# A change to a kernel

A Trainium2 kernel in raw Bass. Each change is traced through the code before it is run; then its result is given, and at the end why.

## The inputs

From the reference program:

~~~python
D_MODEL = 1024
BATCH = 1
SEQ = 256
DEPTH = 2
GRID_W = 64
N_MEM = 256
EPS = 1e-6
POOL_WIDTH = D_MODEL // 2
POOL_GROUPS = 4
POOL_GROUP_W = POOL_WIDTH // POOL_GROUPS
POOL_WINDOWS = (2, 4, 8, 16)
MLA_HEADS = 8
MLA_NOPE = 64
MLA_ROPE = 32
MLA_V = 64
MLA_QK = MLA_NOPE + MLA_ROPE
Q_LORA = D_MODEL // 4
KV_LORA = D_MODEL // 8
ROPE_THETA = 10000.0
Q_BLOCK = 128
W_IN_EVEN = POOL_WIDTH + Q_LORA + KV_LORA + MLA_ROPE
MIX_EVEN = POOL_WIDTH + MLA_HEADS * MLA_V
NA_HEADS = 16
NA_HEAD_DIM = 64
NA_KH = 8
NA_KW = 16
NA_WIDTH = NA_HEADS * NA_HEAD_DIM
MEM_HEADS = 4
MEM_HEAD_DIM = D_MODEL // MEM_HEADS
D_FF = 4 * D_MODEL
N_A = DEPTH // 2
N_B = DEPTH - N_A
D_FF_2 = 2816
D_RNN = 1280
N_GATE_BLOCKS = 5
GATE_BW = D_RNN // N_GATE_BLOCKS
CONV_WIDTH = 4
LRU_C = 8.0
N_HEADS = 16
HEAD_DIM = D_MODEL // N_HEADS
DILATION_PAIRS = ((128, 1), (512, 4), (2048, 16))
N_GROUPS = len(DILATION_PAIRS)
DEEPNORM_ALPHA = float((2 * DEPTH) ** 0.25)
LN_EPS = 1e-5
NEG_INF = -1e30
def setup_inputs(seed=0):
    out = dict(first_inputs(seed))
    for name, value in second_inputs(seed + 1).items():
        if name != "x":
            out[name + "_2"] = value
    return out
def setup_inputs(seed=0):
    import zlib
    import numpy as np
    out = dict(_drawn_inputs(seed))
    spreads = {}
    factors = {'mix_norm_g': 3.968,
     'xattn_norm_g': 8.0,
     'mem_q_g': 8.0,
     'mem_tok_norm_g': 8.0,
     'mem_k_g': 8.0,
     'pool_scale': 4.604,
     'q_lora_g': 8.0,
     'kv_lora_g': 8.0,
     'mla_q_g': 8.0,
     'mla_k_g': 8.0,
     'na_q_g': 8.0,
     'na_k_g': 8.0,
     'na_rpb': 5.233,
     'rg_conv_b_2': 5.529,
     'rg_gate_b_2': 45.699}
    for name, (base, spread) in spreads.items():
        noise = np.random.default_rng([zlib.crc32(name.encode()), seed]).standard_normal(out[name].shape)
        drawn = base * np.exp(spread * noise) if base else spread * noise
        out[name] = __import__('jax').numpy.asarray(drawn.astype(out[name].dtype))
    for name, factor in factors.items():
        out[name] = (out[name] * factor).astype(out[name].dtype)
    return out
~~~

## The kernel

This version passes the check below. Parts that the changes do not touch are left out, as marked.

~~~python
from contextlib import ExitStack
import numpy as np
import concourse.bass as bass
from concourse import mybir
F32 = mybir.dt.float32
F32R = mybir.dt.float32r
ALU = mybir.AluOpType
ACT = mybir.ActivationFunctionType
AX = mybir.AxisListType
P = 128
S = 256
D = 1024
# ... lines 13 to 15 left out
MLA_HEADS, MLA_NOPE, MLA_ROPE, MLA_QK, MLA_V = 8, 64, 32, 96, 64
NA_HEADS = 16
GRID_W, GRID_H = 64, S // 64
NA_KH, NA_KW = 8, 16
# ... lines 20 to 26 left out
HEADS = 16
# ... lines 28 to 30 left out
NEG = -1e30
# ... lines 32 to 51 left out
def starts(table, col=1):
    at, out = 0, {}
    for row in table:
        out[row[0]] = at
        at += row[col]
# ... lines 57 to 66 left out
ACT0 = starts([("lat", 3), ("pool", 4), ("mla", 8), ("mem0", 4), ("ff1_00", 16), ("ff1_01", 16), ("na", 16),
               ("mem1", 4), ("ff1_10", 16), ("ff1_11", 16), ("fi00", FC), ("conv", RC), ("lru", RC // 2),
               ("fi01", FC), ("fi10", FC), ("dil", 16), ("fi11", FC)])
NORM0 = starts([("mem_k", 4), ("lat", 1)])
VEC0 = starts([("mla", 16), ("mq0", 8), ("na", 16), ("mq1", 8)])
ONCE = {"mla": 1, "mq0": 2, "na": 3, "mq1": 4}
PAIR0 = starts([("mla", 4), ("na", 4)])
HEAD0 = starts([("mla", 8), ("mem0", 4), ("na", 16), ("mem1", 4), ("dil", 16)])
BIAS0 = {"na": 0, "dil": 16}
# ... lines 76 to 81 left out
CCOL = starts(CONSTS := [("ident", 128), ("ones", 128), ("pick2", 30), ("pick1", 15), ("rot", 96), ("namask", 64),
                         ("cos", 256), ("sin", 256)])
NCONST = sum(n for _, n in CONSTS)
class Pos:
    def __init__(self, base, i=0, per=0):
        self.base, self.i, self.per = base, i, per
    def __call__(self, k=0):
        if isinstance(self.i, int):
            return self.base + k + self.i * self.per
        return self.i * self.per + (self.base + k)
    def shift(self, k):
        return Pos(self.base + k, self.i, self.per)
    def slot(self):
        return self.base % RING
    def laps(self):
        return Pos(self.base // RING + 1, self.i, self.per // RING)()
def turns(eng, n, size, first=0, last=0):
    assert n % size == 0
    g = n // size
    first, last = min(first, g), min(last, max(g - first, 0))
    mid = g - first - last
    for k in range(first):
        yield k * size, 0
    if mid >= 2:
        with eng.Fori(0, mid) as i:
            yield first * size, i
    else:
        for k in range(first, first + mid):
            yield k * size, 0
    for k in range(g - last, g):
        yield k * size, 0
def build(nc, dram, out):
    ctx = ExitStack()
    with ctx:
        def sb(name, shape, dt=F32):
            return ctx.enter_context(nc.sbuf_tensor(name, shape, dt))
        def sem(name):
            return ctx.enter_context(nc.semaphore(name))
        raw = sb("raw", [P, RING, SLOT])
        w_hi = sb("w_hi", [P, RING, SLOT], F32R)
        w_lo = sb("w_lo", [P, RING, SLOT], F32R)
        x = sb("x", [P, DC, S])
        y = sb("y", [P, DC, S])
        spare = sb("spare", [P, DC, S])
        in_hi = sb("in_hi", [P, DC, S], F32R)
        in_lo = sb("in_lo", [P, DC, S], F32R)
        act_hi = sb("act_hi", [P, FC, S], F32R)
        act_lo = sb("act_lo", [P, FC, S], F32R)
        big = sb("big", [P, 40, S])
        scr = sb("scr", [P, 2304])
        par = sb("par", [P, NPARAM])
        con = sb("con", [P, NCONST])
        tiny = sb("tiny", [P, 126])
        pt = ctx.enter_context(nc.psum_tensor("pt", [P, 8, 512], F32))
        def chunks(t, k, n):
            return t[:, k:k + n, :].rearrange("p k s -> p (k s)")
        ident = con[:, CCOL["ident"]:CCOL["ident"] + P]
        ones = con[:, CCOL["ones"]:CCOL["ones"] + P]
        def pick(name, c):
            if name == "na":
                return con[:, CCOL["pick2"] + 14 - 2 * c:CCOL["pick2"] + 30 - 2 * c]
            return con[0:MLA_QK, CCOL["pick1"] + 7 - c:CCOL["pick1"] + 15 - c]
        rot = con[0:MLA_QK, CCOL["rot"]:CCOL["rot"] + MLA_QK]
# ... lines 145 to 150 stand in the diff
        root = scr[:, 1536:1792]
        rstd = scr[:, 1792:2048]
        rcol = tiny[:, 80:82]
        cos_g = [scr[0:MLA_QK, 1024:1280], scr[0:MLA_QK, 1280:1536]]
        rot_g = [scr[0:MLA_QK, 2056:2152], scr[0:MLA_QK, 2152:2248]]
        turned_sin = [scr[0:MLA_QK, 0:512], scr[0:MLA_QK, 512:1024]]
        all_rstd = scr[0:HEADS, 2048:2304]
        a_square = scr[:, 1024:1536]
        pooled = scr[:, 0:1024]
        mean_sum = scr[:, 2048:2304]
        hroot = [scr[:, 0:512], scr[:, 512:1024]]
        act_a = [scr[:, 0:256], scr[:, 256:512]]
        act_b = [scr[:, 512:768], scr[:, 768:1024]]
        act_c = [scr[:, 1024:1280], scr[:, 1280:1536]]
        sums = [scr[:, 0:1152], scr[:, 1152:2304]]
        na_bias = [scr[:, 1024:1536], scr[:, 1536:2048]]
        na_sums = [scr[:, 0:512], scr[:, 512:1024]]
        eps, lneps = tiny[:, 0:1], tiny[:, 1:2]
        nmax = [tiny[:, 2:4], tiny[:, 4:6]]
        esum = [tiny[:, 6:8], tiny[:, 8:10]]
        rsum = [tiny[:, 10:12], tiny[:, 12:14]]
        q_rstd = tiny[:, 84:116].rearrange("p (t h) -> p t h", t=2)
        decay, minus_decay = tiny[:, 20:30], tiny[:, 116:126]
        halfb = tiny[:, 30:50]
        sp_t, sp_s, sp_q = tiny[:, 50:60], tiny[:, 60:70], tiny[:, 70:80]
        def probs(h):
            return chunks(y, 2 * (h % 2), 2)
        def probs_t(h):
            return chunks(y, 4 + 2 * (h % 2), 2)
        def lru_a(p):
            return chunks(y, 2 * p, 2) if 2 * p < DC else chunks(spare, 0, 2)
        def gain(name, k=0, n=1, rows=P):
            return par[0:rows, PCOL[name] + k:PCOL[name] + k + n]
        loaded = sem("loaded")
        mem_landed = [sem("mem_landed0"), sem("mem_landed1")]
        consts_loaded = sem("consts_loaded")
        more_loaded = sem("more_loaded")
        pool_a_landed = sem("pool_a_landed")
        dist_landed = sem("dist_landed")
        bias_landed = [sem("bias_landed0"), sem("bias_landed1")]
        raw_landed = [sem(f"raw_landed{i}") for i in range(RING)]
        hi_split = sem("hi_split")
        lo_split = sem("lo_split")
        unit_used = sem("unit_used")
        uq_done = sem("uq_done")
        ukv_done = sem("ukv_done")
        acc_free = sem("acc_free")
        in_hi_ready = sem("in_hi_ready")
        in_ready = sem("in_ready")
        act_hi_ready = sem("act_hi_ready")
        act_ready = sem("act_ready")
        sq_made = sem("sq_made")
        sq_ready = sem("sq_ready")
        stat_ready = sem("stat_ready")
        root_ready = sem("root_ready")
        rstd_ready = sem("rstd_ready")
        cols_ready = sem("cols_ready")
        const_ready = sem("const_ready")
        step0 = sem("step0")
        hsq_ready = sem("hsq_ready")
        hsum_ready = sem("hsum_ready")
        hroot_ready = sem("hroot_ready")
        head_normed = sem("head_normed")
        vec_sq = sem("vec_sq")
        vec_sum = sem("vec_sum")
        vec_root = sem("vec_root")
        vec_rstd = sem("vec_rstd")
        spread = sem("spread")
# ... lines 219 to 224 stand in the diff
        rotated = sem("rotated")
        scores_ready = sem("scores_ready")
        bias_masked = sem("bias_masked")
        biased = sem("biased")
        max_ready = sem("max_ready")
        exp_ready = sem("exp_ready")
        group_sum = sem("group_sum")
        probs_ready = sem("probs_ready")
        probs_turned = sem("probs_turned")
        turned_copied = sem("turned_copied")
        heads_out = sem("heads_out")
        tanh_ready = sem("tanh_ready")
        sq_tmp = sem("sq_tmp")
        mixed = sem("mixed")
        pool_read = sem("pool_read")
        conv0 = sem("conv0")
        conv_done = sem("conv_done")
        gelu_sq = sem("gelu_sq")
        gelu_arg = sem("gelu_arg")
        gelu_tanh = sem("gelu_tanh")
        lru_square = sem("lru_square")
        lru_b = sem("lru_b")
        gate_tanh = sem("gate_tanh")
        gated_in = sem("gated_in")
        lru_root = sem("lru_root")
        lru_out = sem("lru_out")
        first_sum = sem("first_sum")
        mean_ready = sem("mean_ready")
        centred = sem("centred")
        lnsq_ready = sem("lnsq_ready")
        var_ready = sem("var_ready")
        var_done = sem("var_done")
        ln_scaled = sem("ln_scaled")
        ln_shifted = sem("ln_shifted")
        ln_root = sem("ln_root")
        ln_out = sem("ln_out")
        dve_step = sem("dve_step")
        act_step = sem("act_step")
        pool_step = sem("pool_step")
        stored = sem("stored")
        block_ = ctx.enter_context(nc.Block())
        @block_.sync
        def _(sp):
            few = PCOL["poolw"]
            sp.dma_start(par[:, 0:few], dram["params"][:, 0:few]).then_inc(loaded, 16)
            for n in range(2):
                sp.dma_start(chunks(spare, 4 * n, 4), dram["mem"][:, 4 * n * S:4 * n * S + 4 * S]
                             ).then_inc(mem_landed[n], 16)
                if n == 0:
                    sp.dma_start(raw[:, 0, 0:WIDTH[0]], dram["mem_k"][0, :, :]).then_inc(raw_landed[0], 16)
            for name, n, width, _ in STREAM:
                size = 4 if n % 4 == 0 else n
                for k, i in turns(sp, n, size, first=1):
                    for j in range(size):
                        u = Pos(UNIT0[name] + k + j, i, size)
                        if u.base == 0:
                            continue
                        if u.base >= RING:
                            sp.wait_ge(lo_split, u(1 - RING))
                        sp.dma_start(raw[:, u.slot(), 0:width], dram[name][Pos(k + j, i, size)(), :, :]
                                     ).then_inc(raw_landed[u.slot()], 16)
                        if u.base == 1:
                            sp.dma_start(con[:, :], dram["consts"]).then_inc(consts_loaded, 16)
# ... lines 288 to 295 left out
        def _(pe):
# ... lines 297 to 300 left out
            def project(name, kc, src, wait_src=None, after=None, each=None, within=None, first_k=0, pending=0):
# ... lines 302 to 309 left out
                if upm == 1 and wait_src:
                    for kq in range(kc):
                        pe.wait_ge(*wait_src(kq))
                        w = slice(kq * P, kq * P + P)
# ... lines 314 to 326 left out
                for k, i in turns(pe, m_n, size, first=1, last=1):
                    for j in range(size):
# ... lines 329 to 335 left out
                        for h in range(upm):
                            u = Pos(u0 + (k + j) * upm + h, i, size * upm)
                            pe.wait_ge(lo_split, u(1))
                            for kk in range(kpu):
# ... lines 340 to 342 left out
                                w = slice(kk * P, kk * P + P)
# ... lines 344 to 357 left out
            def project_tokens(name, within=None):
                u0, halves = UNIT0[name], CHUNKS[name] // 2
                pe.wait_ge(acc_free, ACC0[name])
                for n in range(halves):
                    for q in range(4):
                        u = u0 + 4 * n + q
                        pe.wait_ge(lo_split, u + 1)
                        for kk in range(2):
                            k = 2 * q + kk
                            w = slice(kk * 512, kk * 512 + 512)
                            for t in range(2):
                                ts = slice(t * P, t * P + P)
# ... lines 370 to 391 left out
            def vec_sum_of(name, c):
# ... lines 393 to 395 left out
                if c < 8:
                    h, heads = {"na": (2 * c, con[:, CCOL["pick2"] + 14:CCOL["pick2"] + 16]),
                                "mla": (c, ones[0:rows, 0:1])}.get(name, (c // 2, ones[:, 0:1]))
                    n = 2 if name == "na" else 1
                    if name not in ("na", "mla") and c % 2 == 0:
                        return
                    parts = [sq] if name in ("na", "mla") else [y[:, c - 1, :], sq]
                    for t in range(2):
                        for k, part in enumerate(parts):
                            mm = nc.tensor.matmul(pt[:, 7, HEADS * t + h:HEADS * t + h + n],
# ... lines 406 to 408 left out
                else:
                    n = HEADS if name == "na" else MLA_HEADS
# ... lines 411 to 420 left out
            def spread_pair(name, i, bank):
                n, rows = (HEADS, P) if name == "na" else (MLA_HEADS, MLA_QK)
                for c in range(2):
                    at = 2 * i + c
                    if name == "na":
                        heads = heads_wide[:, at * P:at * P + P]
                    else:
                        heads = ident[0:n, at:at + 1].broadcast_to([n, rows])
# ... lines 429 to 439 left out
            def attend(name, heads, score, turn, value, first=None):
                h0 = HEAD0[name]
                for s in range(heads + 3):
                    if first:
                        first(s)
                    if s < heads:
# ... lines 446 to 449 left out
                        score(s).then_inc(scores_ready, 1)
# ... lines 451 to 462 left out
            def scores_of(q, k, parts, banks=4):
                def go(h):
                    for t in range(2):
                        for n in range(parts):
                            mm = nc.tensor.matmul(pt[:, h % banks, t * S:t * S + S], q(h, n)[:, t * P:t * P + P],
                                                  k(h, n), start=(n == 0), stop=(n == parts - 1))
                    return mm
                return go
# ... lines 471 to 477 left out
            def value_64(v, width):
                def go(h):
                    r = 64 * (h % 2)
                    for kt in range(2):
                        at = kt * width + h * 64
                        mm = nc.tensor.matmul(pt[r:r + 64, 7, 0:S], v[:, at:at + 64],
# ... lines 484 to 513 left out
            for h in range(MLA_HEADS):
# ... lines 515 to 518 left out
                for k in range(2):
                    w = slice(k * 384 + (h % 4) * 96, k * 384 + (h % 4) * 96 + 96)
# ... lines 521 to 531 left out
            for q in range(4):
                w = slice(q * P, q * P + P)
                three(pt[:, q, 0:S], w_hi[:, u % RING, w], w_lo[:, u % RING, w],
                      act_hi[:, 10, :], act_lo[:, 10, :], True, True).then_inc(ukv_done, 1)
            for t in range(2):
                ts = slice(t * P, t * P + P)
# ... lines 538 to 544 left out
            for c in range(8):
                vec_sum_of("mla", c)
            pe.wait_ge(acc_free, ACC0["out_e"])
            for g in range(8):
                if g >= 4:
                    pe.wait_ge(rotated, g - 3)
                nc.tensor.matmul(pt[0:MLA_QK, g % 4, :], rot_g[g // 4], chunks(big, 4 + 2 * g, 2)[0:MLA_QK],
                                 start=True, stop=True).then_inc(turned, 1)
            for c in range(8, 16):
                vec_sum_of("mla", c)
            pe.wait_ge(vec_rstd, ONCE["mla"])
            mla_scores = scores_of(lambda h, n: big[0:MLA_QK, 4 + h, :], lambda h, n: big[0:MLA_QK, 12 + h, :], 1)
            def mla_score(h):
                if h % 2 == 0:
                    pe.wait_ge(vec_normed, PAIR0["mla"] + h // 2 + 1)
                return mla_scores(h)
            def mla_spread(s):
                if s % 2 == 0 and s < 6:
                    if s == 4:
                        pe.wait_ge(vec_normed, PAIR0["mla"] + 2)
                    if s == 2:
                        pe.wait_ge(vec_normed, PAIR0["mla"] + 1)
                    spread_pair("mla", s // 2 + 1, 4 + (s // 2 + 1) % 2)
            spread_pair("mla", 0, 4)
            attend("mla", MLA_HEADS, mla_score, turn_full, value_64(chunks(big, 20, 4), 512), first=mla_spread)
            project("out_e", 8, acts, lambda k: (act_ready, ACT0["mla"] + (0 if k < 4 else pair(k - 4))))
            def memory_attention(l):
                project(f"mq{l}", 8, ins, from_in(f"xa{l}"), after=lambda: stats(f"xa{l}"),
                        each=sums_behind(f"mq{l}", -2, 3))
                for c in range(5, 8):
                    vec_sum_of(f"mq{l}", c)
                mem_v = chunks(big, 32, 8)
                def value(h):
                    for n in range(2):
                        for kt in range(2):
                            at = kt * 1024 + h * 256 + n * P
                            mm = nc.tensor.matmul(pt[:, 7 - 2 * (h % 2), n * S:n * S + S], mem_v[:, at:at + P],
                                                  probs_t(h)[:, kt * S:kt * S + S],
                                                  start=(kt == 0), stop=(kt == 1))
                    return mm
                scores = scores_of(lambda h, n: big[:, 2 * h + n, :], lambda h, n: big[:, 24 + 2 * h + n, :], 2)
                def score(h):
                    pe.wait_ge(q_gained, DC * l + 2 * h + 2)
                    return scores(h)
                if l == 0:
                    pe.wait_ge(head_normed, 4)
                attend(f"mem{l}", MEM_HEADS, score, turn_full, value)
                project(f"mo{l}", 8, acts, from_act(f"mem{l}", lambda k: k // 2 + 1))
            def mlp(l):
                for h in range(2):
                    project(f"ff1_{l}{h}", 8, ins, from_in(f"ff{l}") if h == 0 else None,
                            after=(lambda: stats(f"ff{l}")) if h == 0 else None)
                    project(f"ff2_{l}{h}", 16, acts, from_act(f"ff1_{l}{h}"))
            memory_attention(0)
            mlp(0)
            project("na_q", 8, ins, from_in("mix1"), after=lambda: stats("mix1"),
                    each=sums_behind("na", -2, 3))
            project("na_k", 8, ins, each=sums_behind("na", 6, 0))
            columns_of_rstd("mix1", 2)
            project_tokens("na_v", within=lambda i: [vec_sum_of("na", c) for c in ((13, 14), (15,), ())[min(i, 2)]])
            pe.wait_ge(acc_free, ACC0["na_v"] + 4)
# ... lines 606 to 617 stand in the diff
                    spread_pair("na", s // 4 + 1, 3 + s // 4)
            attend("na", NA_HEADS, na_score, turn_full, value_64(chunks(big, 16, 8), 1024), first=na_spread)
            project("out_o", 8, acts, from_act("na", pair))
            memory_attention(1)
            mlp(1)
            def square_sum(n, k):
                pe.wait_ge(lnsq_ready, DC * n + k + 1)
                return nc.tensor.matmul(pt[:, 5, 0:S], ones, spare[:, k, :], start=(k == 0), stop=(k == DC - 1))
            def into_layer_norm(name, kc, wait_src, n, first_k=0):
                m0 = ACC0[name]
                two = kc > 11
                early = 4 if two else 0
                def each(m):
                    if m.base == FIRST_MEAN - 1:
                        pe.wait_ge(first_sum, (FIRST_MEAN - 1) * (n + 1))
                        nc.tensor.matmul(pt[:, 4, 0:S], ones, mean_sum, start=True, stop=True).then_inc(mean_ready, 1)
                def within():
                    for k in range(early):
                        square_sum(n, k)
                project(name, kc, acts, wait_src, each=each, within=within if two else None, first_k=first_k)
                for k in range(early, FIRST_MEAN):
                    square_sum(n, k)
                for k in range(FIRST_MEAN, DC):
                    mm = square_sum(n, k)
                    mm = nc.tensor.matmul(pt[:, 6, 0:S], ones, y[:, k, :], start=(k == FIRST_MEAN),
                                          stop=(k == DC - 1))
                mm.then_inc(var_ready, 1)
            def swiglu(l, f, source, n):
                project(f"fi{l}{f}", 8, ins, from_in(source) if source else None)
                into_layer_norm(f"fo{l}{f}", FC, from_act(f"fi{l}{f}"), n)
            swiglu(0, 0, "b2", 0)
            project("rg_u", 8, ins, from_in("ln0"))
            u0, m0 = UNIT0["rg_gate"], ACC0["rg_gate"]
            for n in range(RC // 2):
                pe.wait_ge(lo_split, u0 + n + 1)
                pe.wait_ge(act_ready, ACT0["conv"] + 2 * n + 2)
                for q in range(4):
                    b = q + 4 * ((n + 1) % 2)
                    if n:
                        pe.wait_ge(acc_free, m0 + (4 * n + q - 7 if n > 1 else 0))
                    for k in range(2):
                        w = slice((2 * q + k) * P, (2 * q + k) * P + P)
                        mm = three(pt[:, b, 0:S], w_hi[:, (u0 + n) % RING, w], w_lo[:, (u0 + n) % RING, w],
                                   act_hi[:, 2 * n + k, :], act_lo[:, 2 * n + k, :], k == 0, k == 1)
                mm.then_inc(unit_used, 1)
            project("rg_y", 8, ins, pending=4)
            into_layer_norm("rg_out", RC, from_act("lru", lambda k: k // 2 + 1), 1, first_k=RC)
            swiglu(0, 1, "ln1", 2)
            project("kv_k", 8, ins, from_in("ln2"))
            project_tokens("kv_v")
            swiglu(1, 0, None, 3)
# ... lines 669 to 676 stand in the diff
                return mm
            def dil_turn(h):
                pr = probs(h)
                nc.tensor.transpose(pt[:, 6, 0:P], pr[:, 0:P], ident)
                nc.tensor.transpose(pt[:, 6, P:S], pr[:, P:S], ident)
                return nc.tensor.transpose(pt[:, 6, S:TRI], pr[:, S:TRI], ident)
            def dil_value(h):
                r, v = 64 * (h % 2), chunks(big, 32, 8)
                nc.tensor.matmul(pt[r:r + 64, 7, 0:S], v[:, h * 64:h * 64 + 64], probs_t(h)[:, 0:S],
                                 start=True, stop=False)
                return nc.tensor.matmul(pt[r:r + 64, 7, P:S], v[:, 1024 + h * 64:1024 + h * 64 + 64],
                                        probs_t(h)[:, S:TRI], start=False, stop=True)
            attend("dil", HEADS, dil_scores, dil_turn, dil_value)
            into_layer_norm("do", 8, from_act("dil", pair), 4)
            swiglu(1, 1, "ln4", 5)
        @block_.scalar
        def _(act):
            links = [0]
            def link(ins):
                links[0] += 1
                ins.then_inc(act_step, 1)
                act.wait_ge(act_step, links[0])
            def split(u):
                if u.base >= TOTAL:
                    return
                w = slice(0, WIDTH[u.base])
                act.wait_ge(raw_landed[u.slot()], 16 * u.laps() if isinstance(u.i, int) else u.laps() * 16)
                if u.base >= RING:
                    act.wait_ge(unit_used, u(1 - RING))
                nc.scalar.activation(w_hi[:, u.slot(), w], raw[:, u.slot(), w], ACT.Copy).then_inc(hi_split, 1)
            def units(name, upm=1, after=None):
                n = UNITS[name]
                size = 4 if n % 4 == 0 else n
                for k, i in turns(act, n, size, last=1):
                    for j in range(size):
                        split(Pos(UNIT0[name] + k + j + RING, i, size))
                        if after and j % upm == upm - 1:
                            after(Pos((k + j) // upm, i, size // upm))
            def prepare(name, src, scaled=True):
                for k in range(DC):
                    if name == "mt" and k % 4 == 0:
                        act.wait_ge(mem_landed[k // 4], 16)
                    if name not in ("mt", "mix0"):
                        act.wait_ge(acc_free, ACC0[PRODUCER[name]] + k + 1)
                    nc.scalar.activation(in_hi[:, k, :], src[:, k, :], ACT.Copy,
                                         scale=gain(name, k) if scaled else 1.0).then_inc(in_hi_ready, 1)
            def rms_root(name):
                n = RMS.index(name)
                act.wait_ge(stat_ready, n + 1)
                nc.scalar.activation(root, pt[:, 4, 0:S], ACT.Sqrt, bias=eps, scale=1.0 / D).then_inc(root_ready, 1)
            def root_at(name, at=2):
                def go(m):
                    if m.base == at and isinstance(m.i, int):
                        rms_root(name)
                return go
            def mem_k_norms(m):
                g = m.base
                if g < MEM_HEADS:
                    act.wait_ge(acc_free, ACC0["mem_k"] + 2 * g + 2)
                    if g >= 2:
                        act.wait_ge(hsum_ready, g - 1)
# ... lines 738 to 745 left out
            def vec_square(name, c, at):
# ... lines 747 to 749 left out
                nc.scalar.activation(y[0:rows, c % 8, :], big[0:rows, at + c, :], ACT.Square).then_inc(vec_sq, 1)
            def vec_roots(name, width, rows=0):
# ... lines 752 to 756 left out
                nc.scalar.activation(q_rstd[:, :, 0:h],
                                     pt[:, 7, 0:2 * HEADS].rearrange("p (t h) -> p t h", t=2)[:, :, 0:h],
                                     ACT.Sqrt, bias=eps, scale=1.0 / width).then_inc(vec_root, 1)
            def attend(name, heads, exps, width, out_of, bias_load=None):
                h0 = HEAD0[name]
# ... lines 762 to 793 left out
            def exps_dil(h):
                v = sums[h % 2].rearrange("p (g k) -> p g k", g=3)
                for t, r in ((0, slice(0, P)), (1, slice(P, TRI))):
# ... lines 797 to 875 left out
            def queries_after(name, norm, gained=False):
                def go(m):
                    root_at(norm)(m)
                    for c in range(3) if m.base == 3 else [m.base - 1] if m.base > 3 else []:
                        act.wait_ge(acc_free, ACC0[name] + c + 1)
                        vec_square("na" if name == "na_q" else name, c, 0)
# ... lines 882 to 923 left out
            def keys_after(m):
                c = m.base + DC - 1
                act.wait_ge(acc_free, ACC0["na_q"] + c + 1)
                vec_square("na", c, 0)
            def values_after(m):
                if m.base == 0:
                    keys_after(Pos(DC))
                if m.base == 2:
                    vec_roots("na", 64, HEADS)
# ... lines 933 to 935 left out
            def na_bias_load(h):
                if h >= 2:
                    act.wait_ge(biased, h - 1)
                for t in range(2):
                    for r2 in range(2):
                        r = 2 * t + r2
                        at = (GRID_H - 1 - r) * GRID_W
                        act.dma_start(na_bias[h % 2][64 * r2:64 * r2 + 64, t * S:t * S + S],
                                      dram["rpb"][h, :, at:at + S]).then_inc(bias_landed[h % 2], 16)
            na_bias_load(0)
            na_bias_load(1)
            attend("na", NA_HEADS, exps_biased, 512, out_64("na"), bias_load=na_bias_load)
# ... lines 948 to 1038 left out
            attend("dil", HEADS, exps_dil, TRI, out_64("dil"))
# ... lines 1040 to 1043 left out
        def _(dve):
# ... lines 1045 to 1050 left out
            def split(u):
                if u.base >= TOTAL:
                    return
                w = slice(0, WIDTH[u.base])
# ... lines 1055 to 1087 left out
            def scaled_to(t, at, name, base=0):
                def go(m):
                    if m.base == 0 and name:
                        rms_reciprocal(name)
                    v.tensor_tensor(t[:, Pos(at + m.base, m.i, m.per)(), :], pt[:, m.base % 4, 0:S], rstd,
# ... lines 1093 to 1110 left out
            def norm_pair(name, i, at, bank, factor=None):
                rows = P if name == "na" else MLA_QK
                dve.wait_ge(spread, PAIR0[name] + i + 1)
                o = chunks(big, at + 2 * i, 2)[0:rows]
# ... lines 1115 to 1119 left out
                e.then_inc(vec_normed, 1)
            def tokens(name, dest, width, scaled=True, between=None, after_split=None):
                u0, halves = UNIT0[name], CHUNKS[name] // 2
                for n in range(halves):
# ... lines 1124 to 1128 left out
                    for t in range(2):
                        at = t * width + n * 512
                        if scaled:
                            e = v.tensor_scalar(dest[:, at:at + 512], pt[:, 2 * n + t, :], rcol[:, t:t + 1], None,
                                                ALU.mult)
                        else:
                            e = v.tensor_copy(dest[:, at:at + 512], pt[:, 2 * n + t, :])
# ... lines 1136 to 1149 left out
            def attend(name, heads, maxes, norms, out_of, first=None):
                h0 = HEAD0[name]
                for s in range(heads + 4):
# ... lines 1153 to 1159 left out
                    if s < heads:
                        dve.wait_ge(scores_ready, h0 + s + 1)
# ... lines 1162 to 1176 left out
            def maxes_na(h):
                dve.wait_ge(bias_masked, h + 1)
                for t in range(2):
                    ts = slice(t * S, t * S + S)
# ... lines 1181 to 1184 left out
                dve.wait_ge(biased, BIAS0["na"] + h + 1)
                return v.tensor_reduce(nmax[h % 2], na_sums[h % 2].rearrange("p (t k) -> p t k", t=2), AX.X,
                                       ALU.max, negate=True)
            def maxes_dil(h):
                slope = float(2.0 ** (-8.0 * (h + 1) / HEADS))
# ... lines 1190 to 1194 left out
                dve.wait_ge(biased, BIAS0["dil"] + h + 1)
                v.tensor_reduce(nmax[h % 2][:, 0:1], sv[:, :, 0:P], AX.XY, ALU.max, negate=True)
                return v.tensor_reduce(nmax[h % 2][:, 1:2], sv[:, :, P:TRI], AX.XY, ALU.max, negate=True)
            def norms_dil(h):
                dve.wait_ge(group_sum, h + 1)
                for t, r in ((0, slice(0, P)), (1, slice(P, TRI))):
# ... lines 1201 to 1234 left out
            for side, name in ((0, "mlaq"), (1, "mlak")):
                v.tensor_scalar(cos_g[side], cos, gain(name, rows=MLA_QK), None, ALU.mult)
# ... lines 1237 to 1273 left out
            for g in range(8):
                dve.wait_ge(turned, g + 1)
                ts = turned_sin[g % 2].rearrange("p (c s) -> p c s", c=2)
                link(v.tensor_tensor(ts, pt[0:MLA_QK, g % 4, :].rearrange("p (c s) -> p c s", c=2),
                                     sin.unsqueeze(1).broadcast_to([MLA_QK, 2, S]), ALU.mult))
# ... lines 1279 to 1335 left out
            tokens("na_v", chunks(big, 16, 8), 1024, between=lambda: vec_reciprocal("na", HEADS))
            def na_norms(s):
                if s == 0 or (s % 4 == 1 and s < 12):
                    i = (s + 3) // 4
                    norm_pair("na", i, 8, 2 + i, gain("nak"))
            attend("na", NA_HEADS, maxes_na, norms_full, out_64("na"), first=na_norms)
# ... lines 1342 to 1468 left out
            def copied_to(t, at, factor):
                def go(m):
                    v.tensor_scalar(t[:, Pos(at + m.base, m.i, m.per)(), :], pt[:, m.base % 4, 0:S], factor, None,
# ... lines 1472 to 1478 left out
            attend("dil", HEADS, maxes_dil, norms_dil, out_64("dil"))
            units("do", after=into_y(4))
            layer_norm(4)
            swiglu(1, 1, 5)
        @block_.gpsimd
        def _(pool):
            g_ = nc.gpsimd
            def squares(name, src):
                n = RMS.index(name)
                for k in range(DC):
                    if name == "mt" and k % 4 == 0:
                        pool.wait_ge(mem_landed[k // 4], 16)
                    if name not in ("mt", "mix0"):
                        pool.wait_ge(acc_free, ACC0[PRODUCER[name]] + k + 1)
                    if name == "mix0" and k == 0:
                        pool.wait_ge(hsum_ready, 4)
                    summed = name not in ("mt", "mix0") and k > 0
                    g_.tensor_tensor(y[:, k, :], src[:, k, :], src[:, k, :], ALU.mult
                                     ).then_inc(sq_made if summed else sq_ready, 1)
                    if summed:
                        pool.wait_ge(sq_made, (DC - 1) * (n - 2) + k)
                        pool.wait_ge(sq_ready, DC * n + k)
                        g_.tensor_tensor(y[:, 0, :], y[:, 0, :], y[:, k, :], ALU.add).then_inc(sq_ready, 1)
            squares("mt", spare)
            pool.wait_ge(more_loaded, 32)
            squares("mix0", x)
            pool.wait_ge(acc_free, ACC0["in_t"] + 4)
            for h in range(MLA_HEADS):
                g_.tensor_copy(big[64:96, 12 + h, :], big[64:96, 20, :]).then_inc(pool_step, 1)
            pool.wait_ge(rotary_tables, 1)
            for g in range(8):
                pool.wait_ge(turned, g + 1)
                pool.wait_ge(vec_sq, VEC0["mla"] + 2 * g + 2)
                o = big[0:MLA_QK, 4 + 2 * g:6 + 2 * g, :]
                g_.tensor_tensor(o, o, cos_g[g // 4].unsqueeze(1).broadcast_to([MLA_QK, 2, S]), ALU.mult
                                 ).then_inc(rot_cos, 1)
            squares("xa0", x)
            g_.tensor_copy(heads_wide.rearrange("p (h d) -> p h d", h=HEADS),
                           ident[0:HEADS, 0:HEADS].unsqueeze(2).broadcast_to([HEADS, HEADS, 64])
                           ).then_inc(heads_wide_ready, 1)
            def relu_square(l, h):
                name = f"ff1_{l}{h}"
                q0 = [(0, 0), (0, 1), (1, 0), (1, 1)].index((l, h)) * 16
                for k, i in turns(pool, 16, 4):
                    for j in range(4):
                        m = Pos(k + j, i, 4)
                        pool.wait_ge(act_hi_ready, m.shift(ACT0[name])(1))
                        r, sq = act_a[j % 2], act_b[j % 2]
                        g_.tensor_tensor(sq, r, r, ALU.mult).then_inc(sq_tmp, 1)
                        pool.wait_ge(sq_tmp, m.shift(q0)(1))
                        g_.tensor_tensor(act_lo[:, m(), :], sq, act_hi[:, m(), :].bitcast(F32), ALU.subtract
                                         ).then_inc(act_ready, 1)
            def lru_lo(p):
                pool.wait_ge(act_hi_ready, ACT0["lru"] + p + 1)
                g_.tensor_tensor(chunks(act_lo, RC + 2 * p, 2), chunks(big, 2 * p, 2),
                                 chunks(act_hi, RC + 2 * p, 2).bitcast(F32), ALU.subtract).then_inc(act_ready, 1)
            def swiglu_lo(l, f):
                name = f"fi{l}{f}"
                for k, i in turns(pool, FC, 2):
                    for j in range(2):
                        m = Pos(k + j, i, 2)
                        pool.wait_ge(act_hi_ready, m.shift(ACT0[name])(1))
                        g_.tensor_tensor(act_lo[:, m(), :], act_c[j % 2], act_hi[:, m(), :].bitcast(F32),
                                         ALU.subtract).then_inc(act_ready, 1)
            squares("ff0", x)
# ... lines 1544 to 1550 stand in the diff
            squares("xa1", x)
            squares("ff1", x)
            relu_square(1, 0)
            relu_square(1, 1)
            def sum_for_mean(n):
                for k in range(1, FIRST_MEAN):
                    pool.wait_ge(acc_free, LN_ACC[n] + k + 1)
                    if k > 1:
                        pool.wait_ge(first_sum, (FIRST_MEAN - 1) * n + k - 1)
                    g_.tensor_tensor(mean_sum, y[:, 0, :] if k == 1 else mean_sum, y[:, k, :], ALU.add
                                     ).then_inc(first_sum, 1)
            def ln_lo(n):
                for k in range(DC):
                    pool.wait_ge(in_hi_ready, IN0[f"ln{n}"] + k + 1)
                    g_.tensor_tensor(in_lo[:, k, :], x[:, k, :], in_hi[:, k, :].bitcast(F32), ALU.subtract
                                     ).then_inc(in_ready, 1)
            swiglu_lo(0, 0)
            sum_for_mean(0)
            ln_lo(0)
            for k in range(RC):
                pool.wait_ge(act_hi_ready, ACT0["conv"] + k + 1)
                g_.tensor_tensor(act_lo[:, k, :], big[:, k, :], act_hi[:, k, :].bitcast(F32), ALU.subtract
                                 ).then_inc(act_ready, 1)
            for p in range(RC // 2):
                st = chunks(big, 20 + 2 * p, 2)
                pool.wait_ge(lru_root, p + 1)
                pool.wait_ge(gated_in, 2 * p + 2)
                g_.tensor_tensor(st, st, chunks(big, 2 * p, 2), ALU.mult).then_inc(lru_b, 1)
                if p:
                    lru_lo(p - 1)
            lru_lo(RC // 2 - 1)
            sum_for_mean(1)
            ln_lo(1)
            swiglu_lo(0, 1)
            sum_for_mean(2)
            ln_lo(2)
# ... lines 1587 to 1593 stand in the diff
                    pool.wait_ge(probs_turned, HEAD0["dil"] + h - 1)
                g_.tensor_tensor(probs(h)[:, 0:TRI], sv[:, 0:TRI], sv[:, TRI:2 * TRI], ALU.add
                                 ).then_inc(pool_step, 1)
                pool.wait_ge(pool_step, MLA_HEADS + h + 1)
                g_.tensor_tensor(probs(h)[:, 0:TRI], probs(h)[:, 0:TRI], sv[:, 2 * TRI:3 * TRI], ALU.add
                                 ).then_inc(group_sum, 1)
            sum_for_mean(4)
            ln_lo(4)
            swiglu_lo(1, 1)
            sum_for_mean(5)
PRODUCER = {"xa0": "out_e", "ff0": "mo0", "mix1": "ff2_01", "xa1": "out_o", "ff1": "mo1", "b2": "ff2_11"}
def feature_major(a):
    n, d = a.shape
    return np.ascontiguousarray(a.T.reshape(d // P, P, n).transpose(1, 0, 2).reshape(P, -1))
def stationary(w, units_per_chunk=1):
    k, m = w.shape
    u = units_per_chunk
    t = w.reshape(u, k // P // u, P, m // P, P).transpose(3, 0, 2, 1, 4)
    return np.ascontiguousarray(t.reshape(m // P * u, P, k // u))
def moving(w):
    m = w.shape[1]
    t = w.reshape(4, 2, P, m // 512, 512).transpose(3, 0, 2, 1, 4)
    return np.ascontiguousarray(t.reshape(m // 512 * 4, P, 1024))
def vectors(*parts):
    return np.concatenate([p.reshape(-1, P) for p in parts]).T
def constants():
    c = np.zeros((P, NCONST), np.float32)
    c[:, CCOL["ident"]:CCOL["ident"] + P] = np.eye(P)
    c[:, CCOL["ones"]:CCOL["ones"] + P] = 1
    c[:64, CCOL["pick2"] + 14] = 1
    c[64:, CCOL["pick2"] + 15] = 1
    c[:, CCOL["pick1"] + 7] = 1
    half = MLA_ROPE // 2
    for d in range(half):
        c[MLA_NOPE + half + d, CCOL["rot"] + MLA_NOPE + d] = -1
        c[MLA_NOPE + d, CCOL["rot"] + MLA_NOPE + half + d] = 1
    col = np.arange(GRID_W)
    c0 = np.clip(col - NA_KW // 2, 0, GRID_W - NA_KW)
    window = (col[None] >= c0[:, None]) & (col[None] < c0[:, None] + NA_KW)
    c[:, CCOL["namask"]:CCOL["namask"] + GRID_W] = np.tile(np.where(window, 0, NEG), (2, 1))
    freqs = (np.float32(10000.0) ** (-np.arange(half, dtype=np.float32) / half)).astype(np.float32)
    ang = (np.arange(S, dtype=np.float32)[:, None] * freqs[None]).astype(np.float32)
    cos, sin = c[:, CCOL["cos"]:CCOL["cos"] + S], c[:, CCOL["sin"]:CCOL["sin"] + S]
    cos[:MLA_NOPE] = 1
    cos[MLA_NOPE:MLA_QK] = np.tile(np.cos(ang).T, (2, 1))
    sin[MLA_NOPE:MLA_QK] = np.tile(np.sin(ang).T, (2, 1))
    pool = np.zeros((2, P, len(POOL_WINDOWS), S), np.float32)
    t = np.arange(S)
    for g, w in enumerate(POOL_WINDOWS):
        lo = np.clip(t - w // 2, 0, S - 1)
        hi = np.clip(t + w - 1 - w // 2, 0, S - 1)
        inside = (t[:, None] >= lo[None]) & (t[:, None] <= hi[None])
        a = inside / (hi - lo + 1).astype(np.float32)[None] - np.eye(S)
        pool[:, :, g, :] = a.reshape(2, P, S)
    pool = np.ascontiguousarray(pool.transpose(1, 0, 2, 3).reshape(P, -1))
    dist = np.zeros((P, 3, TRI), np.float32)
    for g, d in enumerate(DILATIONS):
        gap = t[:, None] - t[None, :]
        ok = (gap >= 0) & (gap % d == 0) & (gap // d <= REACH)
        full = np.where(ok, -gap.astype(np.float32), np.float32(NEG))
        dist[:, g, :P] = full[:P, :P]
        dist[:, g, P:] = full[P:, :]
    return c, pool, dist.reshape(P, -1)
def windows(rpb):
    out = np.zeros((NA_HEADS, GRID_W, 2 * GRID_H - 1, GRID_W), np.float32)
    rows = rpb[:, NA_KH - GRID_H:NA_KH + GRID_H - 1]
    for c in range(GRID_W):
        c0 = min(max(c - NA_KW // 2, 0), GRID_W - NA_KW)
        at = c0 - c + NA_KW - 1
        out[:, c, :, c0:c0 + NA_KW] = rows[:, :, at:at + NA_KW]
    return out.reshape(NA_HEADS, GRID_W, -1)
# ... lines 1665 to 1721 left out
~~~

## The check

Each version is built for the chip and then run in the instruction-level simulator with its race detector on. The run must end, and the outputs must be finite and agree with the reference within bounds. A version can fail by a data race, a semaphore race, a deadlock, NaN or inf, wrong values, a read of memory that it has not written, or a refusal by the build. The simulator fills memory that was never written with NaN and refuses most reads of bytes that still belong to an earlier tile.

## Change 1, to the kernel above

~~~diff
--- before.py
+++ after.py
@@ -145,6 +145,7 @@
         namask = con[:, CCOL["namask"]:CCOL["namask"] + GRID_W]
         cos = con[0:MLA_QK, CCOL["cos"]:CCOL["cos"] + S]
         sin = con[0:MLA_QK, CCOL["sin"]:CCOL["sin"] + S]
+        padded_k = [con[:, CCOL["cos"]:CCOL["cos"] + S], con[:, CCOL["sin"]:CCOL["sin"] + S]]
         pool_a = chunks(spare, 0, 8).rearrange("p (s g t) -> p s g t", s=2, g=4)
         heads_wide = chunks(spare, 0, 4)[0:HEADS]
         dist = chunks(spare, 0, 8)[:, 0:3 * TRI].rearrange("p (g k) -> p g k", g=3)
@@ -219,6 +220,7 @@
         vec_normed = sem("vec_normed")
         heads_wide_ready = sem("heads_wide_ready")
         q_gained = sem("q_gained")
+        k_padded = sem("k_padded")
         rotary_tables = sem("rotary_tables")
         turned = sem("turned")
         rot_cos = sem("rot_cos")
@@ -606,12 +608,9 @@
             pe.wait_ge(vec_rstd, ONCE["na"])
             pe.wait_ge(heads_wide_ready, 1)
             spread_pair("na", 0, 2)
-            def half(h, base):
-                return big[64 * (h % 2):64 * (h % 2) + 64, base + h // 2, :]
-            na_scores = scores_of(lambda h, n: half(h, 0), lambda h, n: half(h, 8), 1, 2)
+            na_scores = scores_of(lambda h, n: big[:, h // 2, :], lambda h, n: padded_k[h % 2], 1, 2)
             def na_score(h):
-                if h % 4 == 0:
-                    pe.wait_ge(vec_normed, PAIR0["na"] + h // 4 + 1)
+                pe.wait_ge(k_padded, h + 1)
                 return na_scores(h)
             def na_spread(s):
                 if s % 4 == 1 and s < 12:
@@ -669,8 +668,9 @@
             project("dq", 8, ins, from_in("ln3"))
             pe.wait_ge(acc_free, ACC0["dq"] + 24)
             def dil_scores(h):
+                pe.wait_ge(k_padded, NA_HEADS + h + 1)
                 for g in range(3):
-                    q, k = half(h, 8 * g), half(h, 24)
+                    q, k = big[:, 8 * g + h // 2, :], padded_k[h % 2]
                     o = pt[:, 3 * (h % 2) + g, 0:TRI]
                     nc.tensor.matmul(o[:, 0:P], q[:, 0:P], k[:, 0:P], start=True, stop=True)
                     mm = nc.tensor.matmul(o[:, P:TRI], q[:, P:S], k, start=True, stop=True)
@@ -1544,7 +1544,20 @@
             relu_square(0, 0)
             relu_square(0, 1)
             squares("mix1", x)
+            def pad_keys(name, h, at):
+                if h >= 2:
+                    pool.wait_ge(scores_ready, HEAD0[name] + h - 1)
+                col = CCOL["pick2"] + 14 + h % 2
+                g_.tensor_tensor(padded_k[h % 2], big[:, at + h // 2, :], con[:, col:col + 1].broadcast_to([P, S]),
+                                 ALU.mult).then_inc(k_padded, 1)
+            def pad_na(h):
+                if h % 4 == 0:
+                    pool.wait_ge(vec_normed, PAIR0["na"] + h // 4 + 1)
+                pad_keys("na", h, 8)
+            pad_na(0)
             for h in range(NA_HEADS):
+                if h + 1 < NA_HEADS:
+                    pad_na(h + 1)
                 pool.wait_ge(bias_landed[h % 2], 64 * (h // 2 + 1))
                 b = na_bias[h % 2].rearrange("p (q c) -> p q c", c=GRID_W)
                 g_.tensor_tensor(b, b, namask.unsqueeze(1).broadcast_to([P, 8, GRID_W]), ALU.add).then_inc(bias_masked, 1)
@@ -1587,7 +1600,10 @@
             swiglu_lo(1, 0)
             sum_for_mean(3)
             ln_lo(3)
+            pad_keys("dil", 0, 24)
             for h in range(HEADS):
+                if h + 1 < HEADS:
+                    pad_keys("dil", h + 1, 24)
                 pool.wait_ge(exp_ready, HEAD0["dil"] + h + 1)
                 sv = sums[h % 2]
                 if h >= 2:
~~~

### Trace

1. Hunks in order.
 - `padded_k` names two full-height views, [128, 256] each, over the `cos` and `sin` columns of `con`.
 - Semaphore `k_padded` is added.
 - PE "na": `half` goes; the operands become `big[:, h // 2, :]` and `padded_k[h % 2]`; the `vec_normed` wait every fourth head becomes `k_padded` at h+1 on every head.
 - PE "dil": a wait for 16+h+1; the same operand change, key `padded_k[h % 2]`.
 - Pool "na": `pad_keys`, `pad_na`, one call before the loop and one at the head of each trip.
 - Pool "dil": `pad_keys("dil", 0, 24)`, then h+1 at the head of each trip.

2. Arithmetic of the padding. `c[:64, CCOL["pick2"] + 14] = 1` and `c[64:, CCOL["pick2"] + 15] = 1` make columns 14 and 15 the lower and upper half masks. For h=0 column 14 keeps rows 0-63 of chunk 8; for h=1 column 15 keeps rows 64-127 of chunk 8; for h=15 column 15 keeps the upper rows of chunk 15. The old operand took rows `64*(h%2)` of chunk `8 + h//2`, which are the same rows. The contraction is now 128 deep and the other half meets zeros. The other half of q is the neighbouring head, written data, so each extra product is zero. For "dil", chunks 24 to 31 and q chunk 8g+h//2 map the same way. Values agree.

3. Operand legality. The Pool instruction reads SBUF twice and writes SBUF, with no PSUM. All three start at partition 0 and span 128. The mask is [P,1] broadcast to [P,256], matching the output. PE operands are fp32 SBUF, 128 by 128 stationary and 256 or fewer columns moving; outputs keep their banks. Each Q7 core works on its own sixteen partitions here, so no core reads another's row.

4. Do `cos` and `sin` still have readers when Pool overwrites them? Printed readers are DVE: `v.tensor_scalar(cos_g[side], cos, ...)` and the g loop with `sin.unsqueeze(1)`. Pool's own rotary product reads `cos_g`, which is in `scr`. Pool first writes after `vec_normed` reaches 4+0+1 = 5. That fifth increment comes from DVE's first "na" `norm_pair`, later in DVE's queue than every printed cos or sin read; the Trainium skill states that VectorE's queue is strict FIFO. The layer 0 rotation is the only rotary phase printed, and no later phase names these columns. The load of `con` precedes it all. Nothing remains live in the overwritten bytes.

5. Are the "na" keys normalized before Pool reads them? `norm_pair(name, i, at...)` writes chunks 8+2i and 9+2i, which hold heads 4i to 4i+3. `pad_na(0)` waits for 5, `pad_na(4)` for 6, `pad_na(8)` for 7 and `pad_na(12)` for 8; heads between follow in Pool's order. The wait taken from PE is reached through `k_padded`: score 4 needs `k_padded` 5, which Pool posts after `vec_normed` 6. The q chunks that the old wait also covered stay behind the same chain, since DVE copied them earlier. No lost ordering.

6. Reuse of the two slots. `HEAD0` gives na 12 and dil 32. Pad h=2 overwrites slot 0 after `scores_ready` 12+1 = 13, posted by score 0's last matmul. h=3 waits 14, h=15 waits 26, which is score 13. MATMULs complete in program order by the Trainium skill, so the last one's increment covers both row blocks. For "dil", h=2 waits 33, score 0, and h=15 waits 46, score 13. First dil pads have no such wait: are slots still read by na scores 14 and 15? Pool passes `squares("xa1", x)`, which waits on `acc_free` of `out_o`, a projection PE issues after all na attention. Closed.

7. RAW on PE: `k_padded` is posted by Pool alone, in head order, 16 for "na", then 17 to 32 for "dil"; `NA_HEADS + h + 1` gives 17 for h=0 and 32 for h=15. A single producer meets each wait. `pool_step` still counts `MLA_HEADS + h + 1`, since pads do not touch it.

8. Does "na" lock up? Pool: pad 0, pad 1, mask 0, pad 2 (needs score 0), mask 1, pad 3 (score 1), mask 2, pad 4 (score 2 and `vec_normed` 6), mask 3. Score 2 needs pad 2 and bank 0 released by head 0's bias add, which needs mask 0, already posted. `vec_normed` 6 comes from DVE trip s=1, before that trip's mask wait, after trip 0's work with mask 0. PE's spread for it is `first(1)`, ahead of score 1. Middle: pad 8 in trip 7 needs DVE s=5, behind masks through 4. Last: trip 14 pads 15 on score 13; trip 15 pads none. Every need points to an earlier trip. The exact PE waits at 446 to 449 are left out, but a bank release cannot need a later head.

9. Does "dil" lock up? Trip h pads h+1 after score h-1, then waits exp h. Score h+1 therefore waits for trip h-1 to finish: exp h-1 and `probs_turned` 32+h-2, which is head h-3. In a loop of `heads + 3` trips, that transpose falls before score h+1. Score h was padded in trip h-1 before its exp wait. First trip: pads 0 and 1, then exp 0. Last: trip 15 pads nothing. No cycle.

10. Are chunks 24 to 31 final when Pool pads "dil" 0, which has no wait of its own? Pool has passed `sum_for_mean(3)`, whose `acc_free` waits at `LN_ACC[3]+k+1` lie beyond all kv_k and kv_v drains in that counter, and `ln_lo(3)`. PE projects kv_k before `swiglu(1, 0, None, 3)`. The following dq fills 8g+h//2, chunks 0 to 23. The copying calls for kv_k are left out; the printed `copied_to` is a DVE one. The old PE wait on dq plus 24 still stands for q. Later writers of chunks 8 to 15 and 24 to 31 follow the scores, which follow Pool's reads.

11. Name and resources: printed uses of `half` are all replaced, and the `half` in `constants` is local. No SBUF is added; one semaphore joins the list.

12. Weighing: the riskiest access is the unguarded first "dil" pad over slots and keys; the `acc_free` waits in `squares("xa1", x)` and `sum_for_mean(3)` close it. The overwrite of `cos` and `sin` is closed by `vec_normed` 5. No printed line gives a fault, so the forecast is a pass, with left-out lines as the residual doubt.

Verdict before the run: it passes the check (chance of passing: 87 in 100).

### Result

The version passed the check.

## Why change 1 passed

A near version failed with a data race:

~~~text
RaceCondition: Serialization hazard (Pool instruction with Q7 core 4 writing SBUF partitions 64-79 then Pool instruction with Q7 core 0 writing SBUF partitions 64-79): the earlier instruction is Pool instruction #147 and engine Pool is only synchronized with Pool instructions through #146 when the current instruction issues; two Q7 cores both reading, or both writing, the same 16 SBUF partitions at the same time can corrupt data and hang the Pool engine (seen on trn2 hardware). Make the Pool engine wait for the earlier instruction's completion before it issues the current one.
Earlier instruction:
[cut]
~~~

From that version to this one:

~~~diff
--- before.py
+++ after.py
@@ -221,5 +221,4 @@
         heads_wide_ready = sem("heads_wide_ready")
         q_gained = sem("q_gained")
-        pad_zeros = sem("pad_zeros")
         k_padded = sem("k_padded")
         rotary_tables = sem("rotary_tables")
@@ -1546,12 +1545,10 @@
             relu_square(0, 1)
             squares("mix1", x)
-            g_.memset(padded_k[0][64:P], 0.0).then_inc(pad_zeros, 1)
-            g_.memset(padded_k[1][0:64], 0.0).then_inc(pad_zeros, 1)
-            pool.wait_ge(pad_zeros, 2)
             def pad_keys(name, h, at):
                 if h >= 2:
                     pool.wait_ge(scores_ready, HEAD0[name] + h - 1)
-                r = slice(64 * (h % 2), 64 * (h % 2) + 64)
-                g_.tensor_copy(padded_k[h % 2][r], big[r, at + h // 2, :]).then_inc(k_padded, 1)
+                col = CCOL["pick2"] + 14 + h % 2
+                g_.tensor_tensor(padded_k[h % 2], big[:, at + h // 2, :], con[:, col:col + 1].broadcast_to([P, S]),
+                                 ALU.mult).then_inc(k_padded, 1)
             def pad_na(h):
                 if h % 4 == 0:
~~~

The easiest place to break is the new Pool work in `pad_keys`, beside Pool instructions that span all 128 partitions. Pool cores are counted from the operand's start partition. Start 0 gives partitions 64-79 to core 4; start 64 gives them to core 0. The rule in the message: two cores must not both read, or both write, the same 16 partitions unless Pool has waited for the earlier instruction.

The near version had operands starting at 64: `g_.memset(padded_k[0][64:P], 0.0)`, and the `tensor_copy` over `r` for odd heads. The message names core 4, then core 0, both writing partitions 64-79. The cut message does not print the pair. Likely #147 is the last add of `squares("mix1", x)`, writing `y[:, 0, :]` from start 0. The waits before that add cover its predecessors, which fits "only synchronized with Pool instructions through #146", and no wait follows it before the memset. An odd-head copy after a full-height mask add is another possible pair.

The passing version writes all of `padded_k[h % 2]` and reads `big[:, at + h // 2, :]` and a full mask column. Every operand starts at 0, as in the neighbouring Pool instructions, so each core keeps its own partitions. The mask column supplies the zeros.

On a chip. No chip run of this version is shown, and a pass in the simulator leaves that open.

The trace in hindsight. Step 3 comes closest to the deciding fact: "All three start at partition 0 and span 128", and each core stays on its own sixteen partitions. It used this for reads of another core's rows, and did not ask whether neighbouring Pool instructions with another start could put two cores on the same partitions. The weighing in step 12 therefore named the "dil" pad as riskiest and missed this hazard. Steps 8 and 9 rested partly on left-out `attend` bodies, and step 10 on the left-out kv_k copying calls; the run ended without a deadlock or race in the simulator, which settles those doubts for that run only.

To carry over. When Pool instructions are added, compare the start partition of each operand with those of Pool instructions not yet waited for: where their ranges overlap, a start of 64 beside a start of 0 assigns the same 16 partitions to different cores.
